# Two transformer layers: adaLN, bidirectional mLSTM with MLA, GQA, feed-forward

A Trainium2 kernel in Tile, and a series of changes to it. Each change is traced through the code, then its result is given.

The kernel runs two layers over 256 context tokens and 1024 sequence tokens: layer 0 mixes a two-direction recurrent branch with latent attention, layer 1 uses grouped-query attention, and `finish` adds the output projection and the feed-forward part. `load` issues its transfers on `nc.sync`; most weights and activations are split into a high and a low F32R part, and three matmuls per block accumulate their product in PSUM. ScalarE and VectorE move results out of PSUM, while GpSimd does elementwise work in SBUF. The `Act` tiles live in `actp`, a pool with one slot per tag, which `Slots`, `hbt` and `araw` borrow through tags of the same naming. All semaphores are generated from the tracked accesses, and a tile's slot passes on only after every accessor of that tile is done.

## The inputs

The reference program's inputs, by name, type and shape:

~~~text
x: float32 [1, 1024, 1024]
c: float32 [1, 1024]
ctx: float32 [1, 256, 1024]
c_ctx: float32 [1024]
l0_ada_w: float32 [1024, 6144]
l0_ada_b: float32 [6144]
l0_norm1: float32 [1024]
l0_w_in: float32 [1024, 2480]
l0_mla_q_norm: float32 [256]
l0_mla_w_uq: float32 [256, 768]
l0_mla_kv_norm: float32 [128]
l0_mla_w_ukv: float32 [128, 1024]
l0_ml_conv: float32 [3, 1024]
l0_ml_gate_b: float32 [16]
l0_ml_head_norm: float32 [512]
l0_w_out: float32 [1024, 1024]
l0_norm2: float32 [1024]
l0_w1: float32 [1024, 4096]
l0_w2: float32 [4096, 1024]
l1_ada_w: float32 [1024, 6144]
l1_ada_b: float32 [6144]
l1_norm1: float32 [1024]
l1_w_in: float32 [1024, 1536]
l1_q_norm: float32 [128]
l1_k_norm: float32 [128]
l1_w_out: float32 [1024, 1024]
l1_norm2: float32 [1024]
l1_w1: float32 [1024, 4096]
l1_w2: float32 [4096, 1024]
final_norm: float32 [1024]
~~~

## The kernel

This version passes the check below. Parts that the changes do not touch are left out, as marked.

~~~python
import math
from contextlib import ExitStack
import numpy as np
import concourse.bass as bass
import concourse.tile as tile
from concourse import mybir
from concourse._compat import with_exitstack
F32 = mybir.dt.float32
F32R = mybir.dt.float32r
AF = mybir.ActivationFunctionType
OP = mybir.AluOpType
AX = mybir.AxisListType
PSUM = bass.MemoryType.PSUM
DRAM = bass.MemoryType.DRAM
P = 128
D = 1024
KT = 8
CTX = 256
SEQ = 1024
T = CTX + SEQ
NTT = T // P
DFF = 4096
EPS = 1e-6
GRID_W = 64
THETA = 10000.0
NEG = -1.0e30
BLK_ALL = [(0, 256, 1), (256, 512, 0), (768, 512, 0)]
BLK_X = [(256, 512, 0), (768, 512, 0)]
def blk_of(t0):
    return 0 if t0 < 256 else (1 if t0 < 768 else 2)
VEC = {}
# ... lines 32 to 37 left out
NVEC = _off
@with_exitstack
def body(ctx: ExitStack, tc: tile.TileContext, a, out, dbg=None, mark=lambda label: None):
    nc = tc.nc
    act, dve, pool, pe = nc.scalar, nc.vector, nc.gpsimd, nc.tensor
    def load(dst, src):
        nc.sync.dma_start(dst, src)
    def dump(name, ap):
        if dbg is not None and name in dbg:
            pool.dma_start(dbg[name], ap)
    consts = ctx.enter_context(tc.tile_pool(name="consts", bufs=1))
    dram = ctx.enter_context(tc.tile_pool(name="dram", bufs=1, space=DRAM))
    actp = ctx.enter_context(tc.tile_pool(name="actp", bufs=1, reuse_waits="tile"))
    ident = consts.tile([P, P], F32, name="ident")
    load(ident, a["ident"])
    cv = consts.tile([P, KT, 2], F32, name="cv")
    load(cv, a["cvec"])
    vec = consts.tile([P, NVEC], F32, name="vec")
    load(vec, a["vecs"])
    ones = consts.tile([P, P], F32, name="ones")
    dve.memset(ones, 1.0)
    epsc = consts.tile([P, 1], F32, name="epsc")
    dve.memset(epsc, EPS)
    cs = consts.tile([P, KT, 32], F32, name="cs")
    dve.memset(cs, 0.0)
    silu_c = act.activation(cs[:, :, 0:2], cv, AF.Silu)
    def table_after(ins):
        with tc.issue_after(ins.ins):
            act.preload_act_table_set("natural_log_exp_and_others")
    table_after(silu_c)
    def V(name):
        o, w = VEC[name]
        return vec[:, o:o + w]
    mods = [consts.tile([P, 2, 48], F32, name=f"mods{i}") for i in range(2)]
    coefA = {}
    def mm3(ps, whi, wlo, xhi, xlo, start, stop):
        pe.matmul(ps, whi, xhi, start=start, stop=False)
        pe.matmul(ps, whi, xlo, start=False, stop=False)
        pe.matmul(ps, wlo, xhi, start=False, stop=stop)
    def split_w(raw, hi, lo, eng_hi=act, eng_lo=pool):
        if eng_hi is act:
            act.copy(hi, raw)
# ... lines 80 to 82 left out
    def adaln(*args, **kw):
        for _ in adaln_steps(*args, **kw):
            pass
    def adaln_small(L, g, psp, tmpp):
        w = a[f"l{L}_ada_w"]
        ps = psp.tile([P, 512], F32, name="ps_ada", tag="N", bufs=2)
        for k in range(KT):
            raw = [tmpp.tile([P, 512], F32, name="ada_raw", tag=t, bufs=n)
# ... lines 91 to 96 left out
        adaln_end(L, g, ps, psp.tile([P, 4, P], F32, name="pt_ada", tag="N", bufs=2), tmpp, "sq")
        yield
    def adaln_steps(L, g, rawp, psp, tmpp, ptag, araw=None, stag="ada_sb"):
        w = a[f"l{L}_ada_w"]
        ps = psp.tile([P, 512], F32, name="ps_ada", tag=ptag)
        for k in range(KT):
            for i in range(2):
                raw = (rawp.tile([P, 1024], F32, name="ada_raw", tag="ada_raw") if rawp is not None
                       else araw[k % 2][:, i * 1024:(i + 1) * 1024])
                load(raw, w[k * P:(k + 1) * P, g * 2048 + i * 1024:g * 2048 + (i + 1) * 1024])
                for j in (2 * i, 2 * i + 1):
                    pe.matmul(ps[32 * j:32 * j + 32, :], cs[:, k, :], raw[:, (j % 2) * 512:(j % 2) * 512 + 512],
                              start=(k == 0), stop=(k == KT - 1))
            yield
        adaln_end(L, g, ps, psp.tile([P, 4, P], F32, name="pt_ada", tag=ptag), tmpp, stag)
    def adaln_first(rawp, psp):
        w = a["l0_ada_w"].rearrange("p (w e c) -> p w e c", w=6, e=2)
        raws = {}
        def fetch(e, k):
            raws[e, k] = rawp.tile([P, 2, 512], F32, name="ada_raw", tag="ada_raw")
            load(raws[e, k], w[k * P:(k + 1) * P, 0:2, e, :])
        def mm(e, k, ps):
            for j in range(4):
                pe.matmul(ps[32 * j:32 * j + 32, :], cs[:, k, :], raws[e, k][:, j // 2, (j % 2) * 256:(j % 2) * 256 + 256],
                          start=(k == 0), stop=(k == KT - 1))
        def end(e, ps):
            sb = rawp.tile([P, 1024], F32, name="ada_sb", tag="ada_raw")[:, 0:256]
            act.copy(sb, ps)
            pt = psp.tile([P, 2, P], F32, name="pt_ada", tag="ada")
# ... lines 126 to 128 left out
            def part(ap):
                return ap.rearrange("p (w e q i) -> p e w q i", w=2, e=2, q=2)[:, e]
# ... lines 131 to 140 left out
    def adaln_end(L, g, ps, pt, tmpp, stag):
        sb = (tmpp.tile([P, 1024], F32, name="ada_sb", tag=stag)[:, 0:512] if stag == "ada_raw"
              else tmpp.tile([P, 512], F32, name="ada_sb", tag=stag, bufs=2))
# ... lines 144 to 152 left out
    def coef(L, which):
        gname, ci = (f"l{L}_norm1", 1) if which == 1 else (f"l{L}_norm2", 4)
        t = consts.tile([P, 2, 8], F32, name=f"coef{L}{which}")
# ... lines 156 to 159 left out
    def token_proj(A, tt, w, ps):
        whi, wlo = w
        m = KT // len(whi)
        for k in range(KT):
            n = ps.shape[-1]
            wh, wl = whi[k // m][:, k % m, :n], wlo[k // m][:, k % m, :n]
            pe.matmul(ps, A.hi(k, tt * P, P), wh, start=(k == 0), stop=False)
            pe.matmul(ps, A.hi(k, tt * P, P), wl, start=False, stop=False)
            pe.matmul(ps, A.lo(k, tt * P, P), wh, start=False, stop=(k == KT - 1))
    class Slots:
        def __init__(self):
            self.n = {"w_hi": 0, "w_lo": 0}
        def tile(self, shape, dt, name, tag):
            u = self.n[tag] % 2
            self.n[tag] += 1
            return actp.tile(shape, dt, name=name, tag=f"act_{tag[2:]}{u}0")
    def split_half(src, hi, lo, rawp, eng_lo=pool):
        raw = rawp.tile([P, 512], F32, name="raw", tag="raw")
# ... lines 178 to 185 left out
    def load_wmov(src, c0, n, wp, rawp, pairs=(0, 1, 2, 3), got=None):
        sv = src.rearrange("(k p) c -> p k c", p=P)
        his, los = got if got is not None else ([], [])
        for j in pairs:
            hi = wp.tile([P, 2, 512], F32R, name="w_hi", tag="w_hi")
            lo = wp.tile([P, 2, 512], F32R, name="w_lo", tag="w_lo")
            for i in range(2):
                split_half(sv[:, 2 * j + i, c0:c0 + n], hi[:, i, :n], lo[:, i, :n], rawp, eng_lo=pool if i else dve)
            his.append(hi)
            los.append(lo)
        return his, los
    def load_w256(src, c0, wp, rawp):
        sv = src.rearrange("(k p) c -> p k c", p=P)
        his, los = [], []
        for j in range(2):
            hi = wp.tile([P, 4, 256], F32R, name="w_hi", tag="w_hi")
            lo = wp.tile([P, 4, 256], F32R, name="w_lo", tag="w_lo")
# ... lines 203 to 209 left out
    def load_wsta(src, wp, rawp, eng_lo=None):
        hi = wp.tile([P, KT, P], F32R, name="w_hi", tag="w_hi")
        lo = wp.tile([P, KT, P], F32R, name="w_lo", tag="w_lo")
# ... lines 213 to 222 left out
    def rstd_small(y, ss, n, pool_):
        v = pool_.tile(list(ss.shape), F32, name="rsv")
        w = pool_.tile(list(ss.shape), F32, name="rsw")
        dve.tensor_scalar(v, ss, 1.0 / n, EPS, op0=OP.mult, op1=OP.add)
        rsqrt(y, v, w)
    def rstd_block(xk, n, psp, tmpp, ptag="N", adder=dve):
        acc = tmpp.tile([P, 512], F32, name="acc", tag="acc", bufs=1)
        first = None
        for k in range(KT):
            sq = tmpp.tile([P, 512], F32, name="sq", tag="sq", bufs=2)
# ... lines 233 to 237 left out
        ps = psp.tile([P, 512], F32, name="ps_sum", tag=ptag)
        pe.matmul(ps[:, :n], ones, acc[:, :n], start=True, stop=True)
        rs = tmpp.tile([P, 512], F32, name="rs", tag="rs", bufs=1)
        v = tmpp.tile([P, 512], F32, name="var", tag="acc", bufs=1)
        w = tmpp.tile([P, 512], F32, name="rw", tag="sq", bufs=2)
# ... lines 243 to 245 left out
    class Norm:
        def __init__(self, xk, n, psp, tmpp, adder=pool, w=512, rbufs=1):
            self.xk, self.n, self.psp, self.tmpp, self.adder, self.w, self.rbufs = xk, n, psp, tmpp, adder, w, rbufs
            self.sqs = []
        def sq(self, k):
            n = self.n
            sq = self.tmpp.tile([P, self.w], F32, name="sq", tag="sq", bufs=2)
# ... lines 253 to 260 left out
            if k == 1:
                self.acc = self.tmpp.tile([P, self.w], F32, name="acc", tag="acc", bufs=1)
            self.adder.tensor_tensor(self.acc[:, :n], (self.first if k == 1 else self.acc)[:, :n], sq[:, :n],
                                     op=OP.add)
        def squares(self, most):
            while self.sqs and most:
                k, sq = self.sqs.pop(0)
                most -= 1
                if k == 0:
                    self.ps = self.psp.tile([P, 512], F32, name="ps_sum", tag="N", bufs=2)
                pe.matmul(self.ps[:, :self.n], ones, sq[:, :self.n], start=(k == 0), stop=(k == KT - 1))
        def total(self):
# ... lines 273 to 276 left out
            else:
                ps = self.psp.tile([P, 512], F32, name="ps_sum", tag="N", bufs=2)
                pe.matmul(ps[:, :n], ones, self.acc[:, :n], start=True, stop=True)
            self.rs = tmpp.tile([P, self.w], F32, name="rs", tag="rs", bufs=self.rbufs)
            v = tmpp.tile([P, self.w], F32, name="var", tag="nu", bufs=2)
            w = tmpp.tile([P, self.w], F32, name="rw", tag="nu", bufs=2)
            act.activation(v[:, :n], ps[:, :n], AF.Identity, bias=epsc, scale=1.0 / D)
            rsqrt(self.rs[:, :n], v[:, :n], w[:, :n])
        def out(self, k, t0, cA, cB, A, lo_eng=dve):
            n = self.n
            u = self.tmpp.tile([P, self.w], F32, name="nu", tag="nu", bufs=2)
# ... lines 288 to 295 left out
    class Queue:
        def __init__(self):
            self.q = []
        def put(self, *fns):
            self.q.extend(fns)
        def step(self, n=1):
            for _ in range(min(n, len(self.q))):
                self.q.pop(0)()
        def drain(self):
            self.step(len(self.q))
    class Act:
        def __init__(self, what, halves=(0, 1), blks=(0, 1, 2)):
            self.h = {}
            for u in halves:
                for b in blks:
                    for part in ("hi", "lo"):
                        self.h[part, u, b] = actp.tile([P, 4, BLK_ALL[b][1]], F32R, name=f"{what}_{part}{u}{b}",
# ... lines 313 to 319 left out
        def hi(self, k, t0, n):
            return self.at("hi", k, t0, n)
        def lo(self, k, t0, n):
            return self.at("lo", k, t0, n)
        def half(self, part, u, t0, n):
            b = blk_of(t0)
            o = t0 - BLK_ALL[b][0]
            return self.h[part, u, b][:, :, o:o + n]
    def dump_act(name, A):
        if dbg is not None and name in dbg:
            s0 = T - dbg[name].shape[-1]
            for (part, u, b), t in A.h.items():
                if part == "hi":
                    b0, n, _ = BLK_ALL[b]
                    pool.dma_start(dbg[name][:, 4 * u:4 * u + 4, b0 - s0:b0 - s0 + n], t.bitcast(F32))
    xt_d = a["xT"].rearrange("(k p) t -> p k t", p=P)
    LNS = math.log(float(128 ** -0.5))
    SIG = [1, 0] + list(range(9, 1, -1))
    og_d = dram.tile([NTT, P, 512], F32, name="og_d")
    rows_d = dram.tile([2, NTT * 8, P], F32, name="rows_d")
    H1 = Act("hA")
    mid = ExitStack()
    lv = mid.enter_context(tc.tile_pool(name="lv", bufs=1, side="right", reuse_waits="tile"))
    col = lv.tile([P, 2, NTT, 6, 4], F32, name="col")
    dec = lv.tile([P, NTT, 2, 4], F32, name="dec")
    lnsc = lv.tile([P, 1], F32, name="lnsc")
    dve.memset(lnsc, LNS)
    misc = lv.tile([P, NTT, 416], F32, name="misc")
    w0s = ExitStack()
    w0p = w0s.enter_context(tc.tile_pool(name="w0p", bufs=4, reuse_waits="tile"))
    w0raw = w0s.enter_context(tc.tile_pool(name="w0raw", bufs=4, reuse_waits="tile"))
    sm = ExitStack()
    gat = sm.enter_context(tc.tile_pool(name="gatp", bufs=1, reuse_waits="tile")).tile([P, NTT, 16], F32, name="gat")
    psp = sm.enter_context(tc.tile_pool(name="psP", bufs=3, space=PSUM, reuse_waits="tile"))
    def p_misc(tts):
        for tt in tts:
            ps = psp.tile([P, 512], F32, name="ps_m", tag="A")
# ... lines 357 to 359 left out
    with ExitStack() as s:
        rawp = s.enter_context(tc.tile_pool(name="ada_rawp", bufs=8, reuse_waits="tile"))
        nps = s.enter_context(tc.tile_pool(name="ps0", bufs=2, space=PSUM, reuse_waits="tile"))
        mark("ada0")
        xinp = s.enter_context(tc.tile_pool(name="xinp", bufs=3, reuse_waits="tile"))
        nrm = s.enter_context(tc.tile_pool(name="nrm", bufs=1, reuse_waits="tile"))
        xin = {}
        def x_load(i):
            xin[i] = xinp.tile([P, KT, 256], F32, name="xb", tag="xb")
            load(xin[i], xt_d[:, :, 256 * i:256 * i + 256])
# ... lines 370 to 374 left out
        def x_mod(i, nm, ks=range(KT)):
            r = 1 if i == 0 else 0
            for k in ks:
                nm.out(k, 256 * i, coefA[(0, 1)][:, r, :], mods[0][:, r, 0:8], H1)
        coefA[(0, 1)] = consts.tile([P, 2, 8], F32, name="coef01")
# ... lines 380 to 386 left out
        ps = [nps.tile([P, 256], F32, name="ps_ada", tag="ada") for e in range(2)]
# ... lines 388 to 419 left out
    with ExitStack() as s:
        s.enter_context(sm)
        tmpp = s.enter_context(tc.tile_pool(name="w0tmp", bufs=2, reuse_waits="tile"))
        gp = s.enter_context(tc.tile_pool(name="gp", bufs=1, reuse_waits="tile"))
        gps = s.enter_context(tc.tile_pool(name="gps", bufs=2, space=PSUM, reuse_waits="tile"))
        gpad = gp.tile([P, NTT, P], F32, name="gpad", tag="g0")
# ... lines 426 to 429 left out
        jmat = gp.tile([P, P], F32, name="jmat")
        load(jmat, a["jmat"])
        onec = gp.tile([64, 1], F32, name="onec")
        dve.memset(onec, 1.0)
        GI = gp.tile([P, T], F32, name="GI")
        GF = gp.tile([64, T], F32, name="GF")
        pool.memset(GI, 0.0)
        pool.memset(GF, 0.0)
        for c0 in range(0, NTT, 4):
            n = min(4, NTT - c0)
            pf = gps.tile([P, 4, P], F32, name="pf")
            pb = gps.tile([P, 4, P], F32, name="pb")
# ... lines 442 to 454 left out
        def ch(ap):
            return ap.rearrange("p (c t) -> p c t", t=P)
        dve.tensor_scalar(gi, gi, gbi, None, op0=OP.add)
        dve.tensor_scalar(GF, GF, gbf, None, op0=OP.add)
        t1 = gp.tile([64, T], F32, name="g_t1")
# ... lines 460 to 466 left out
        reset = gp.tile([64, T], F32, name="reset", tag="g0")
        pool.memset(reset, 1.0)
        pool.memset(ch(reset)[:, :, 0:1], 0.0)
        b = gp.tile([64, T], F32, name="g_b")
        dve.tensor_tensor_scan(b, reset, GF, 0.0, op0=OP.mult, op1=OP.add)
        mx = gp.tile([64, T + 1], F32, name="g_m")
        pool.memset(mx[:, 0:1], 0.0)
        dve.tensor_tensor_scan(mx[:, 1:T + 1], GF, gi, 0.0, op0=OP.add, op1=OP.max)
        QA = gp.tile([P, T], F32, name="QA")
        QB = gp.tile([P, T], F32, name="QB")
# ... lines 477 to 486 left out
        d1 = gp.tile([64, NTT, 1], F32, name="g_d1")
        dve.tensor_tensor(d1, mprev, nMe, op=OP.add)
        act.activation(d1, d1, AF.Exp)
        d2 = gp.tile([64, NTT, 2, 4], F32, name="g_d2")
# ... lines 491 to 493 left out
        ones64 = gp.tile([64, P], F32, name="ones64")
        pool.memset(ones64, 1.0)
        pd = gps.tile([P, 80], F32, name="pd", bufs=1)
        pe.matmul(pd, ones64, d2.rearrange("p c d h -> p (c d h)"), start=True, stop=True)
        dve.tensor_copy(dec.rearrange("p c d h -> p (c d h)"), pd)
        colb = gp.tile([P, NTT, 6, 4], F32, name="colb")
        for c in range(NTT):
            pq = gps.tile([P, 3, P], F32, name="pq", tag="pf")
# ... lines 502 to 507 left out
        pj = gps.tile([P, NTT * 24], F32, name="pj", tag="pb")
        pe.matmul(pj, jmat, colb.rearrange("p c q h -> p (c q h)"), start=True, stop=True)
        dve.tensor_copy(col[:, 1].rearrange("p c q h -> p (c q h)"), pj)
        for d in range(2):
            pr = gps.tile([P, P], F32, name="prow", tag="pf")
            cr = gp.tile([P, 80], F32, name="colr", bufs=2)
            pool.tensor_copy(cr.rearrange("p (c q h) -> p c q h", c=NTT, q=2), col[:, d, :, 1:4:2, :])
            pe.transpose(pr[0:80, :], cr, ident)
            rw = gp.tile([P, P], F32, name="rows", bufs=2)
# ... lines 517 to 519 left out
        lst = lp.tile([P, NTT, 2], F32, name="mst", bufs=1)
        lrs = lp.tile([P, NTT, 2], F32, name="mrst", bufs=1)
        for tt in range(NTT):
            for i, (c0, n) in enumerate(((0, 256), (256, 128))):
                sq = lp.tile([P, 256], F32, name="msq", bufs=2)
# ... lines 525 to 531 left out
        ckt = lp.tile([P, 2, NTT, 16], F32, name="ckt", bufs=1)
        load(ckt, a["tab_kpe"])
        x0, x1 = misc[:, :, 384:400], misc[:, :, 400:416]
        kt_ = [lp.tile([P, NTT, 16], F32, name=f"kpt{i}", bufs=1) for i in range(4)]
# ... lines 536 to 541 left out
        hn = tmpp.tile([P, 512], F32, name="hn", bufs=1)
        load(hn, a["l0_ml_head_norm"].rearrange("(o f) -> o f", o=1).to_broadcast([P, 512]))
        for tt in range(NTT):
            ps = psp.tile([P, 512], F32, name="ps_o", tag="A")
            token_proj(H1, tt, w, ps)
            og = tmpp.tile([P, 512], F32, name="og", tag="og")
# ... lines 548 to 551 left out
    dump("dec", dec)
    mlx = ExitStack()
    mlp = mlx.enter_context(tc.tile_pool(name="mlp", bufs=1, side="right", reuse_waits="tile"))
    qk = mlp.tile([P, 8, T], F32, name="qk")
    vaug = mlp.tile([P, NTT, 4, 129], F32, name="vaug")
    pool.memset(vaug[:, :, :, 128:129], 1.0)
    with ExitStack() as s:
        psp = s.enter_context(tc.tile_pool(name="psP2", bufs=3, space=PSUM, reuse_waits="tile"))
        tmpp = s.enter_context(tc.tile_pool(name="w0tmp2", bufs=1, reuse_waits="tile"))
        mark("p_qk")
        cvo = VEC["conv"][0]
        for ft in range(8):
            fhi, flo = load_wsta(a["w0_qk"][ft], w0p, w0raw)
            pre = tmpp.tile([P, T + 4], F32, name="pre", tag="pre", bufs=1)
            for c in (0, 257, 258, T + 3):
                pool.memset(pre[:, c:c + 1], 0.0)
            for (t0, n, r) in BLK_ALL:
                ps = psp.tile([P, 512], F32, name="ps_q", tag="A")
# ... lines 570 to 584 left out
        for tt in range(NTT):
            ps = psp.tile([P, 512], F32, name="ps_v", tag="A")
# ... lines 587 to 594 left out
    with ExitStack() as s:
        mp = s.enter_context(tc.tile_pool(name="mlw", bufs=1, reuse_waits="tile"))
        masks = mp.tile([P, 2, P], F32, name="masks")
        load(masks, a["masks"])
        wk_ = s.enter_context(tc.tile_pool(name="mwork", bufs=2, reuse_waits="tile"))
        hbt = [actp.tile([P, n // P, 4, P], F32, name=f"hb{b}", tag=f"act_hi0{b}")
               for b, (t0, n, r) in enumerate(BLK_ALL)]
        araw = [actp.tile([P, 2048], F32, name=f"araw{i}", tag=f"act_lo0{i + 1}") for i in range(2)]
        def hb(n):
            b = blk_of(n * P)
            return hbt[b][:, n - BLK_ALL[b][0] // P]
        C = [mp.tile([P, 4, 129], F32, name=f"C{d}") for d in range(2)]
        mps = s.enter_context(tc.tile_pool(name="mps", bufs=1, space=PSUM, reuse_waits="tile"))
        visited = set()
        def decays(c, d):
            cl = col[:, d, c]
            src = rows_d[d, c * 8:c * 8 + 8].rearrange("(o q h) t -> o q h t", o=1, q=2)
            bd = wk_.tile([P, 4, P], F32, name="bd", bufs=3)
            load(bd, src[:, 0].to_broadcast([P, 4, P]))
            bq = None
            if c > 0:
                bq = wk_.tile([P, 4, P], F32, name="bq", bufs=3)
                load(bq, src[:, 1].to_broadcast([P, 4, P]))
            Dm = wk_.tile([P, 4, P], F32, name="Dm", bufs=3)
# ... lines 619 to 623 left out
        def intra(c, d, Dm, bq):
# ... lines 625 to 627 left out
            pS = mps.tile([P, 4, P], F32, name="pS", tag="S")
            for h in range(4):
                pe.matmul(pS[:, h, :], qk[:, 4 + h, tsl], qk[:, h, tsl], start=True, stop=True)
            St = wk_.tile([P, 4, P], F32, name="St")
            dve.tensor_tensor(St, pS, Dm, op=OP.mult)
            qs = wk = None
            if c > 0:
                qs = wk_.tile([P, 4, P], F32, name="qs")
                pool.tensor_tensor(qs, bq, qk[:, 0:4, tsl], op=OP.mult)
            if c < NTT - 1:
                pk = mps.tile([P, 4, P], F32, name="pk", tag="pk")
                for h in range(4):
                    pe.transpose(pk[:, h, :], qk[:, 4 + h, tsl], ident)
                wk = wk_.tile([P, 4, P], F32, name="wk")
# ... lines 642 to 644 left out
        def mstep(c, d, St, qs, wk):
            n = c if d == 0 else SIG[c]
            cl = col[:, d, c]
            num = [mps.tile([P, 2, 129], F32, name="num", tag="num", bufs=2) for _ in range(2)]
# ... lines 649 to 653 left out
            dn = wk_.tile([P, 4], F32, name="dn")
# ... lines 655 to 657 left out
            if c < NTT - 1:
                for u in range(2):
                    up = mps.tile([P, 2, 129], F32, name="up", tag="up", bufs=2)
# ... lines 661 to 682 left out
        def readout(n):
            og = wk_.tile([P, 512], F32, name="og_in", bufs=2)
            load(og, og_d[n])
            ss = wk_.tile([P, 4], F32, name="ss")
            sq = wk_.tile([P, 4, P], F32, name="rsq", tag="Dm", bufs=3)
            for h in range(4):
                act.activation(sq[:, h, :], hb(n)[:, h, :], AF.Square, accum_out=ss[:, h:h + 1])
            rr = wk_.tile([P, 4], F32, name="rr")
# ... lines 691 to 695 left out
        def readout_t(n, y, psp, tag, bufs):
            py = psp.tile([P, 4, P], F32, name="py", tag=tag, bufs=bufs)
            for h in range(4):
                pe.transpose(py[:, h, :], y[:, h, :], ident)
            mh, ml = mix.half("hi", 1, n * P, P), mix.half("lo", 1, n * P, P)
            act.copy(mh, py)
            dve.tensor_tensor(ml, py, mh.bitcast(F32), op=OP.subtract)
# ... lines 703 to 727 left out
    def attn_pools(s):
        spp = s.enter_context(tc.tile_pool(name="attp", bufs=4, reuse_waits="tile"))
        sp = s.enter_context(tc.tile_pool(name="att", bufs=1, reuse_waits="tile"))
        ps = s.enter_context(tc.tile_pool(name="attps", bufs=1, space=PSUM, reuse_waits="tile"))
        return sp, spp, ps
    def rsums(sp, sm, rsum):
        if sm.shape[-1] > 1:
            tot = sp.tile([P, 2], F32, name="tot", bufs=2)
# ... lines 736 to 739 left out
    def attention(sp, spp, ps, units, nk_of, pre, q_of, k_of, v_of, post, fresh_keys=None):
        at = {}
        def put(t, order, fn):
            at.setdefault(t, []).append((order, len(at.setdefault(t, [])), fn))
        def plan(u, ta):
            nk = nk_of(u)
            ch = [(0, 256)] if nk == 256 else [(1024, 256), (0, 512), (512, 512)]
            m = len(ch)
            S = {}
            def open_():
                S["mx"] = sp.tile([P, 2, 3], F32, name="mxs", bufs=3)
                S["nm"] = sp.tile([P, 2], F32, name="nm", bufs=3)
                S["sm"] = sp.tile([P, 2, 3], F32, name="sm", bufs=3)
                S["q"] = q_of(u)
                S["k"] = k_of(u)
                sb = ps.tile([P, 2, 256], F32, name="sb", tag="S", bufs=7)
# ... lines 756 to 768 left out
            def piece(qi, i):
                S[qi, i] = ps.tile([P, 512], F32, name="st", tag="S", bufs=7)
# ... lines 771 to 774 left out
            def ex(qi, i):
                if i == 0:
                    S["p", qi] = spp.tile([P, T], F32, name="pt")
                k0, n = ch[i]
                act.activation(S["p", qi][:, k0:k0 + n], S[qi, i], AF.Exp, bias=S["nm"][:, qi:qi + 1],
                               accum_out=S["sm"][:, qi, i:i + 1])
            nkt = nk // P
            ng = nkt // 2
            def tr(g):
                tp = ps.tile([P, 2, 256], F32, name="tp", tag="S", bufs=7)
# ... lines 785 to 788 left out
                hi = sp.tile([P, 2, 256], F32R, name="phi", bufs=2)
                lo = sp.tile([P, 2, 256], F32R, name="plo", bufs=2)
# ... lines 791 to 793 left out
            def pv(g):
                if g == 0:
                    S["o"] = ps.tile([P, 256], F32, name="o", tag="O", bufs=1)
                hi, lo = S.pop(("g", g))
                for kk in range(2):
                    ops = v_of(u, 2 * g + kk)
                    for idx, (v, w) in enumerate(ops):
                        pe.matmul(S["o"], v, (hi if w == 0 else lo)[:, kk, :], start=(g == 0 and kk == 0 and idx == 0),
                                  stop=(g == ng - 1 and kk == 1 and idx == len(ops) - 1))
            late = fresh_keys is not None and u[1] == 0 and u[0] % 2 == 0
            put(ta - (3 if fresh_keys else 2), -1, lambda: pre(u))
            if late:
                put(ta, 1.5, lambda: fresh_keys(u))
            put(ta, 2.5 if late else 1, open_)
            if m == 1:
                for qi in range(2):
                    put(ta + 1, 3, lambda qi=qi: ex(qi, 0))
                end = ta + 1
                tb = ta + 3
            else:
                for j, (qi, i) in enumerate(((0, 1), (0, 2), (1, 1), (1, 2))):
                    put(ta + 1 + j, 1, lambda qi=qi, i=i: piece(qi, i))
                for qi in range(2):
                    for i in range(3):
                        put(ta + 3 + 2 * qi + i // 2, 3, lambda qi=qi, i=i: ex(qi, i))
                end = ta + 5
                tb = ta + 7
            return S, end, tb, ng, tr, pv
        ta, tb_free = 3, 0
        for u in units:
            S, end, tb, ng, tr, pv = plan(u, ta)
            tb = max(tb, tb_free)
            for g in range(ng):
# ... lines 827 to 834 left out
    with ExitStack() as s:
        mp = s.enter_context(tc.tile_pool(name="mla", bufs=1, reuse_waits="tile"))
        lat = mp.tile([P, 3, 2, T], F32R, name="lat")
        kop = [mp.tile([P, 2, T], F32R, name=f"kop{i}") for i in range(2)]
        sp, spp, ps = attn_pools(s)
        wp = s.enter_context(tc.tile_pool(name="mlaw", bufs=1, reuse_waits="tile"))
        st_ = {}
        def q_weights(h):
            if h == 8:
                return
            wq = wp.tile([P, 2, P], F32, name="uq_raw")
            load(wq, a["w0_uq"][h])
            whi = wp.tile([P, 2, P], F32R, name="uq_hi")
            wlo = wp.tile([P, 2, P], F32R, name="uq_lo")
            split_w(wq, whi, wlo)
            st_["w", h] = (whi, wlo)
        units = [(h, t0) for h in range(8) for t0 in range(0, T, 256)]
        def tab_slice(i):
            if i < len(units):
                t0 = units[i][1]
                st_["tab", i] = wp.tile([P, 256], F32, name="tab")
                load(st_["tab", i], a["tab_mla"][units[i][0] % 2, :, t0:t0 + 256])
        wr = spp.tile([P, 2, 8, 64], F32, name="ukv_raw", tag="pt")
        load(wr, a["w0_ukv"])
        uhi = mp.tile([P, 2, 8, 64], F32R, name="ukv_hi")
        ulo = mp.tile([P, 2, 8, 64], F32R, name="ukv_lo")
        split_w(wr, uhi, ulo)
        q_weights(0)
        tab_slice(0)
        gq, gkv = V("q_norm"), V("kv_norm")
        for t0 in range(0, NTT, 2):
            pl = ps.tile([P, 4, P], F32, name="pl", tag="S", bufs=7)
            pl2 = ps.tile([P, 4, P], F32, name="pl2", tag="S", bufs=7)
            for u in range(2):
                tt = t0 + u
                pe.transpose(pl[:, u, :], misc[:, tt, 0:128], ident)
                pe.transpose(pl[:, 2 + u, :], misc[:, tt, 128:256], ident)
                pe.transpose(pl2[:, u, :], misc[:, tt, 256:384], ident)
                pe.transpose(pl2[0:96, 2 + u, :], misc[:, tt, 320:416], ident)
            tsl = slice(t0 * P, (t0 + 2) * P)
            for i, (src, g) in enumerate(((pl[:, 0:2, :], gq[:, 0:1]), (pl[:, 2:4, :], gq[:, 1:2]),
                                          (pl2[:, 0:2, :], gkv[:, 0:1]))):
                src = src.rearrange("p u t -> p (u t)")
                act.activation(lat[:, i, 0, tsl], src, AF.Copy, scale=g)
                dve.scalar_tensor_tensor(lat[:, i, 1, tsl], src, g, lat[:, i, 0, tsl].bitcast(F32),
                                         op0=OP.mult, op1=OP.subtract)
            src = pl2[64:96, 2:4, :].rearrange("p u t -> p (u t)")
            for kp, o in ((kop[0], 64), (kop[0], 96), (kop[1], 0), (kop[1], 32)):
                act.copy(kp[o:o + 32, 0, tsl], src)
                dve.tensor_tensor(kp[o:o + 32, 1, tsl], src, kop[0][64:96, 0, tsl].bitcast(F32), op=OP.subtract)
        for n, y in outs:
            readout_t(n, y, ps, "S", 7)
        mix.h.update(Act("mix", halves=(0,)).h)
        mark("mla")
        mid.close()
        mp = s.enter_context(tc.tile_pool(name="mla2", bufs=1, reuse_waits="tile"))
        rsm = mp.tile([P, NTT, 8], F32, name="rsm")
        def fresh_keys(u):
            h = u[0]
            for (k0, n, r) in BLK_ALL:
                pk = ps.tile([P, 512], F32, name="pkn", tag="S", bufs=7)
                wh, wl = [w[:, 0, h:h + 2, :].rearrange("p h e -> p (h e)") for w in (uhi, ulo)]
                mm3(pk[:, :n], wh, wl, lat[:, 2, 0, k0:k0 + n], lat[:, 2, 1, k0:k0 + n], True, True)
                for i in range(2):
                    o = slice(64 * i, 64 * i + 64)
                    act.copy(kop[i][o, 0, k0:k0 + n], pk[o, :n])
                    dve.tensor_tensor(kop[i][o, 1, k0:k0 + n], pk[o, :n], kop[i][o, 0, k0:k0 + n].bitcast(F32),
                                      op=OP.subtract)
        def pre(u):
            h, t0 = u
            whi, wlo = st_["w", h]
            n = 256
            pq = ps.tile([P, n], F32, name="pq_", tag="S", bufs=7)
            for k in range(2):
                mm3(pq, whi[:, k, :], wlo[:, k, :], lat[:, k, 0, t0:t0 + n], lat[:, k, 1, t0:t0 + n], k == 0, k == 1)
            qf = sp.tile([P, n], F32, name="qf")
            dve.tensor_tensor(qf, pq, st_.pop(("tab", units.index(u))), op=OP.mult)
            tab_slice(units.index(u) + 1)
            if t0 == T - 256:
                q_weights(h + 1)
            qhi = sp.tile([P, n], F32R, name="qhi", bufs=2)
            qlo = sp.tile([P, n], F32R, name="qlo", bufs=2)
            act.copy(qhi, qf)
            pool.tensor_tensor(qlo, qf, qhi.bitcast(F32), op=OP.subtract)
            st_[u] = (qhi, qlo)
        def values(h):
            vt = mp.tile([P, NTT, 4, P], F32R, name="vt", tag="vt")
            st_["v"] = vt
            for tt in range(NTT):
                pv_ = ps.tile([P, 4, 64], F32, name="pv_", tag="S", bufs=7)
# ... lines 925 to 929 left out
                dve.tensor_tensor(vt[:, tt, :, 64:128], pv_, vt[:, tt, :, 0:64].bitcast(F32), op=OP.subtract)
        def v_of(u, kt):
            h, t0 = u
            if h % 4 == 0 and t0 == 0 and kt == 0:
# ... lines 934 to 936 left out
        def post(u, o, sm):
            h, t0 = u
            if h % 2 == 0 and t0 == 0:
                st_["o"] = mp.tile([P, T], F32, name="op_", tag="op_", bufs=1)
# ... lines 941 to 943 left out
            th = sp.tile([P, 256], F32, name="oth")
# ... lines 945 to 947 left out
            if h % 2 == 1:
                pr = ps.tile([P, 2, P], F32, name="pr", tag="S", bufs=7)
                for v in range(2):
                    ex = sp.tile([P, 2, 64], F32, name="ex", bufs=2)
                    dve.tensor_copy(ex, rsm[:, t0 // P + v, h - 1:h + 1].unsqueeze(2).to_broadcast([P, 2, 64]))
                    pe.transpose(pr[:, v, :], ex.rearrange("p a b -> p (a b)"), ident)
                of = sp.tile([P, 256], F32, name="of")
                dve.tensor_tensor(of, op_[:, cs_], pr.rearrange("p u t -> p (u t)"), op=OP.mult)
                hi, lo = mix.hi(h // 2, t0, 256), mix.lo(h // 2, t0, 256)
                act.copy(hi, of)
                pool.tensor_tensor(lo, of, hi.bitcast(F32), op=OP.subtract)
        attention(sp, spp, ps, units, lambda u: 256 if u[1] == 0 else T,
                  pre, lambda u: st_.pop(u), lambda u: (kop[u[0] % 2][:, 0], kop[u[0] % 2][:, 1]), v_of, post, fresh_keys)
    dump_act("mix", mix)
    def open_finish(side):
        s = ExitStack()
        tp = s.enter_context(tc.tile_pool(name="ft", bufs=2, side=side, reuse_waits="tile"))
        wA = (Slots() if side == "right" else
              s.enter_context(tc.tile_pool(name="wA", bufs=2, side=side, reuse_waits="tile")))
        rawp = s.enter_context(tc.tile_pool(name="fraw", bufs=4, side=side, reuse_waits="tile"))
        return s, tp, wA, rawp
    def finish(L, M, x_src, blk_ids, wout, w1, w2, pools, before_last, tail, after, behind, aside=()):
# ... lines 970 to 976 left out
        with ExitStack() as s:
            psp = s.enter_context(tc.tile_pool(name="psF", bufs=3, space=PSUM, reuse_waits="tile"))
            ws = [load_wsta(wout[0], wA, rawp)]
            xp = s.enter_context(tc.tile_pool(name="xTp", bufs=1, side="right" if L else "left", reuse_waits="tile"))
            xb = {b: xp.tile([P, KT, BLK_ALL[b][1]], F32, name=f"xT{b}") for b in blk_ids}
            def xk(b, t0, n):
                o = t0 - BLK_ALL[b][0]
                return lambda k: xb[b][:, k, o:o + n]
            x_src(xb[blk_ids[0]], blk_ids[0])
            H = Act.__new__(Act)
            H.h = {}
            def norm_tail(nm, b, t0, n, r):
                def total():
                    if t0 == BLK_ALL[b][0]:
                        H.h.update(Act(f"hF{L}", blks=(b,)).h)
                    nm.total()
                bg.put(total, *[lambda k=k: nm.out(k, t0, cA[:, r, :], cB[:, r, :], H) for k in range(KT)])
            with ExitStack() as s1:
                wp = s1.enter_context(tc.tile_pool(name="wop", bufs=6, reuse_waits="tile"))
# ... lines 996 to 999 left out
                for b, t0, n, r in cut:
                    x = xk(b, t0, n)
                    nm = Norm(x, n, psp, tp, adder=dve)
                    for ft in range(8):
                        whi, wlo = ws[ft]
                        p = psp.tile([P, 512], F32, name="p_wo", tag="A")
# ... lines 1006 to 1015 left out
            hp = hs2.enter_context(tc.tile_pool(name="fh", bufs=1, reuse_waits="tile"))
            wp = hs2.enter_context(tc.tile_pool(name="fw2", bufs=2, reuse_waits="tile"))
            hp2 = hs.enter_context(tc.tile_pool(name="fh2", bufs=1, side="left" if L else "right", reuse_waits="tile"))
            F, wa = {}, {}
            def phA_load(f):
                wa[f] = load_wsta(w1[f], wA, rawp, eng_lo=pool)
                bhi = wp.tile([P, D], F32R, name="w2_hi")
                blo = wp.tile([P, D], F32R, name="w2_lo")
# ... lines 1024 to 1027 left out
                ghi = pool_.tile([P, T], F32R, name=f"g_hi{f % 3}")
                glo = pool_.tile([P, T], F32R, name=f"g_lo{f % 3}")
                F[f] = (bhi, blo, ghi, glo)
            def phA_mm(f, blks):
                ahi, alo = wa[f]
                _, _, ghi, glo = F[f]
                for (b, t0, n, r) in blks:
                    p = psp.tile([P, 512], F32, name="p_a", tag="A")
# ... lines 1036 to 1038 left out
                    t = tp.tile([P, 512], F32, name="relu", tag="nu", bufs=2)
# ... lines 1040 to 1043 left out
            def phA(f):
                phA_load(f)
                phA_mm(f, blks)
            def phB1(fs, d, b, t0, n, r):
                p = psp.tile([P, 512], F32, name="p_b", tag="B")
# ... lines 1049 to 1055 left out
            NF = DFF // P
# ... lines 1057 to 1093 left out
    xsp = dram.tile([P, KT, SEQ], F32, name="xsp")
    H = Act.__new__(Act)
# ... lines 1096 to 1099 left out
    def before_l1():
# ... lines 1101 to 1103 left out
        nx["v32"] = ls1.enter_context(tc.tile_pool(name="gqav", bufs=1, side="right", reuse_waits="tile")).tile(
# ... lines 1105 to 1113 left out
    def gains(tb):
        gr = tb.tile([P, 2, P], F32, name="gr")
        load(gr[:, 0, :], a["l1_q_norm"].rearrange("(o f) -> o f", o=1).to_broadcast([P, P]))
        load(gr[:, 1, :], a["l1_k_norm"].rearrange("(o f) -> o f", o=1).to_broadcast([P, P]))
        return gr
    def sumsq(src3, nh, dst):
        for h in range(nh):
            sq = tp.tile([P, P], F32, name="gsq", tag="acc", bufs=1)
            act.activation(sq, src3[:, h, :], AF.Square, accum_out=dst[:, h:h + 1])
    def tables(i, tt, gr, tmp):
        g4 = gr[:, i, :].rearrange("p (a j f) -> p a j f", a=2, j=2)
        cst = tmp.tile([P, 2, 64], F32, name="cst")
        load(cst, a["tab_gqa"][tt])
        c3 = cst[:, 0, :].rearrange("p (a f) -> p a f", a=2)
        s3 = cst[:, 1, :].rearrange("p (a f) -> p a f", a=2)
        t = tmp.tile([P, 2, 2, 2, 32], F32, name="gtb", bufs=2)
        for j in range(2):
            pool.tensor_tensor(t[:, 0, :, j, :], g4[:, :, j, :], c3, op=OP.mult)
            pool.tensor_tensor(t[:, 1, :, j, :], g4[:, :, 1 - j, :], s3, op=OP.mult)
        return t
    def rope(src, nh, t, dst):
        u = tp.tile([P, 4, P], F32, name="ru", tag="nu", bufs=2)
        w = tp.tile([P, 4, P], F32, name="rw_", tag="sq", bufs=2)
        cb = t[:, 0].rearrange("p a j f -> p (a j f)").unsqueeze(1).to_broadcast([P, nh, P])
        dve.tensor_tensor(u[:, :nh, :], src, cb, op=OP.mult)
        s4 = src.rearrange("p h (a j f) -> p h a j f", a=2, j=2)
        w4 = w[:, :nh, :].rearrange("p h (a j f) -> p h a j f", a=2, j=2)
        u4 = u[:, :nh, :].rearrange("p h (a j f) -> p h a j f", a=2, j=2)
        d4 = dst.rearrange("p h (a j f) -> p h a j f", a=2, j=2)
        for j in range(2):
            sb = t[:, 1, :, j, :].unsqueeze(1).to_broadcast([P, nh, 2, 32])
            dve.tensor_tensor(w4[:, :, :, j, :], s4[:, :, :, 1 - j, :], sb, op=OP.mult)
            pool.tensor_tensor(d4[:, :, :, j, :], u4[:, :, :, j, :], w4[:, :, :, j, :],
                               op=OP.subtract if j == 0 else OP.add)
    def kv_l1(bg, psp, xp):
        mark("l1kv")
        kT = nx["kT"] = ls1.enter_context(tc.tile_pool(name="gqak", bufs=1, side="right", reuse_waits="tile")).tile(
            [P, 2, 2, T], F32R, name="kT")
        with ExitStack() as s:
            tb = s.enter_context(tc.tile_pool(name="ktab", bufs=1, reuse_waits="tile"))
            tmp = s.enter_context(tc.tile_pool(name="ktmp", bufs=2, reuse_waits="tile"))
            gr = gains(tb)
            kst = tb.tile([P, NTT, 2], F32, name="kst")
            def values(tt):
                p = psp.tile([P, 512], F32, name="p_v", tag="A")
                token_proj(H, tt, nx["w"], p[:, :256])
                act.copy(nx["v32"][:, tt, :], p[:, :256])
                bg.step(3)
            def keys(tt):
                p = psp.tile([P, 512], F32, name="p_k", tag="A")[:, :256]
                token_proj(H, tt, ([wk[:, 0]], [wk[:, 1]]), p)
                ktok = tmp.tile([P, 2, P], F32, name="ktok", bufs=4)
                k3 = p.rearrange("p (h e) -> p h e", h=2)
                sumsq(k3, 2, kst[:, tt, :])
                if tt < 2:
                    dve.tensor_tensor(ktok, k3, gr[:, 1, :].unsqueeze(1).to_broadcast([P, 2, P]), op=OP.mult)
                else:
                    rope(k3, 2, tables(1, tt - 2, gr, tmp), ktok)
                krs = tmp.tile([P, 2], F32, name="krs")
                rstd_small(krs, kst[:, tt, :], 128, tmp)
                for h in range(2):
                    dve.tensor_scalar(ktok[:, h, :], ktok[:, h, :], krs[:, h:h + 1], None, op0=OP.mult)
                turn.append((tt, ktok))
                if len(turn) > 2:
                    turned(*turn.pop(0))
                bg.step(2)
            def turned(tt, ktok):
                pk = psp.tile([P, 512], F32, name="p_kt", tag="B")[:, :256].rearrange("p (h e) -> p h e", h=2)
                for h in range(2):
                    pe.transpose(pk[:, h, :], ktok[:, h, :], ident)
                tsl = slice(tt * P, (tt + 1) * P)
                act.copy(kT[:, :, 0, tsl], pk)
                dve.tensor_tensor(kT[:, :, 1, tsl], pk, kT[:, :, 0, tsl].bitcast(F32), op=OP.subtract)
            turn = []
            for tt in range(6):
                values(tt)
                if tt == 2:
                    wk = xp.tile([P, 2, KT, 256], F32R, name="wk", tag="xT1")
# ... lines 1192 to 1202 left out
    def x_input(dst, b):
        t0, n, r = BLK_ALL[b]
        load(dst, xt_d[:, :, t0:t0 + n])
# ... lines 1206 to 1208 left out
    with ExitStack() as s:
        gp = s.enter_context(tc.tile_pool(name="gqaq", bufs=1, side="right", reuse_waits="tile"))
        qtok = gp.tile([P, 8, 8, P], F32, name="qtok")
        with ExitStack() as s1:
            w1x = s1.enter_context(tc.tile_pool(name="w1x", bufs=2, reuse_waits="tile"))
            tb = s1.enter_context(tc.tile_pool(name="gtab", bufs=1, reuse_waits="tile"))
            tmp = s1.enter_context(tc.tile_pool(name="gtmp", bufs=2, reuse_waits="tile"))
            psp = s1.enter_context(tc.tile_pool(name="psG", bufs=8, space=PSUM, reuse_waits="tile"))
            gr = gains(tb)
            qst = tb.tile([P, 8, 8], F32, name="qst")
            mark("l1q")
            slots = Slots()
            w = load_wmov(a["l1_w_in"], 0, 512, wA, rawp, (0, 1))
            w = load_wmov(a["l1_w_in"], 0, 512, w1x, rawp, (2, 3), w)
            for g in range(2):
                for tt in range(8):
                    if g == 0 and tt == 4:
                        wn = load_wmov(a["l1_w_in"], 512, 512, slots, rawp, (0, 1))
                    p = psp.tile([P, 512], F32, name="p_q", tag="A")
# ... lines 1228 to 1231 left out
                    qrs = tmp.tile([P, 4], F32, name="qrs")
                    rstd_small(qrs, qs_, 128, tmp)
                    dve.tensor_scalar(qrs, qrs, float(128 ** -0.5), None, op0=OP.mult)
                    qd = qtok[:, tt, 4 * g:4 * g + 4, :]
                    rope(q3, 4, tables(0, tt, gr, tmp), qd)
                    pool.tensor_tensor(qd, qd, qrs.unsqueeze(2).to_broadcast([P, 4, P]), op=OP.mult)
                if g == 0:
                    w = load_wmov(a["l1_w_in"], 512, 512, wA, rawp, (2, 3), wn)
# ... lines 1240 to 1245 left out
        gp = s.enter_context(tc.tile_pool(name="gqa2", bufs=1, reuse_waits="tile"))
        rsm = gp.tile([P, 8, 8], F32, name="rsm1")
        st_ = {}
        def pre(u):
            h, t0 = u
            if t0 == 0 and h % 4 == 0:
                kv = h // 4
                vv = gp.tile([P, 2, NTT, P], F32R, name="vv", tag="vv", bufs=2)
                src = v32[:, :, kv * P:(kv + 1) * P]
                act.copy(vv[:, 0], src)
                pool.tensor_tensor(vv[:, 1], src, vv[:, 0].bitcast(F32), op=OP.subtract)
                st_["v", kv] = vv
            pq = ps.tile([P, 2, P], F32, name="pqt", tag="S", bufs=7)
            for v in range(2):
                pe.transpose(pq[:, v, :], qtok[:, t0 // P + v, h, :], ident)
            qhi = sp.tile([P, 256], F32R, name="qhi", bufs=3)
            qlo = sp.tile([P, 256], F32R, name="qlo", bufs=3)
            pqf = pq.rearrange("p u t -> p (u t)")
            act.copy(qhi, pqf)
            dve.tensor_tensor(qlo, pqf, qhi.bitcast(F32), op=OP.subtract)
            st_[u] = (qhi, qlo)
        def v_of(u, kt):
            vv = st_["v", u[0] // 4]
            return [(vv[:, 0, kt, :], 0), (vv[:, 0, kt, :], 1), (vv[:, 1, kt, :], 0)]
        def post(u, o, sm):
            h, t0 = u
            rsums(sp, sm, rsm[:, t0 // P:t0 // P + 2, h])
            pr = ps.tile([P, 2, P], F32, name="pr", tag="S", bufs=7)
            for v in range(2):
                pe.transpose(pr[:, v, :], rsm[:, t0 // P + v, h:h + 1].to_broadcast([P, P]), ident)
            rb = sp.tile([P, 256], F32, name="rb", bufs=1)
            act.copy(rb, pr.rearrange("p u t -> p (u t)"))
            of = sp.tile([P, 256], F32, name="of", bufs=2)
# ... lines 1279 to 1287 left out
    def x_spilled(dst, b):
        t0, n, r = BLK_ALL[b]
        load(dst, xsp[:, :, t0 - CTX:t0 - CTX + n])
# ... lines 1291 to 1331 left out
def _tiles_kf(w):
    k, f = w.shape
    return w.reshape(k // P, P, f // P, P).transpose(2, 1, 0, 3)
# ... lines 1335 to 1375 left out
def kernel(**inputs):
# ... lines 1377 to 1381 left out
    for name, arr in data.items():
        arrays[f"in_{name}_dram"] = arr
        aps[name] = nc.dram_tensor(f"in_{name}_dram", arr.shape, mybir.dt.from_np(arr.dtype), kind="ExternalInput").ap()
    out = nc.dram_tensor("out_0_dram", (D, SEQ), F32, kind="ExternalOutput").ap()
# ... lines 1386 to 1390 left out
~~~

## The check

Each version is built for the chip and then run in the instruction-level simulator with its race detector on. The run must end, and the outputs must be finite and agree with the reference within bounds. A version can fail by a data race (a PSUM bank conflict among them), a semaphore race, a deadlock, NaN or inf, wrong values, a read of memory that it has not written, or a refusal by the build. The simulator fills memory that was never written with NaN and refuses most reads of bytes that still belong to an earlier tile. Tile gives a tile its slot at its first write; tiles of one tag take their slots in the order in which the code first writes them, while other ready work may be reordered; a deadlock over slots is found when the kernel is built.

## Change 1, to the kernel above

This one passes the check and is taken as given; a later change starts from it.

~~~diff
--- before.py
+++ after.py
@@ -346,8 +346,8 @@
     dve.memset(lnsc, LNS)
     misc = lv.tile([P, NTT, 416], F32, name="misc")
     w0s = ExitStack()
-    w0p = w0s.enter_context(tc.tile_pool(name="w0p", bufs=4, reuse_waits="tile"))
-    w0raw = w0s.enter_context(tc.tile_pool(name="w0raw", bufs=4, reuse_waits="tile"))
+    w0p = w0s.enter_context(tc.tile_pool(name="w0p", bufs=4, side="right", reuse_waits="tile"))
+    w0raw = w0s.enter_context(tc.tile_pool(name="w0raw", bufs=4, side="right", reuse_waits="tile"))
     sm = ExitStack()
     gat = sm.enter_context(tc.tile_pool(name="gatp", bufs=1, reuse_waits="tile")).tile([P, NTT, 16], F32, name="gat")
     psp = sm.enter_context(tc.tile_pool(name="psP", bufs=3, space=PSUM, reuse_waits="tile"))
@@ -551,7 +551,7 @@
     dump("col", col)
     dump("dec", dec)
     mlx = ExitStack()
-    mlp = mlx.enter_context(tc.tile_pool(name="mlp", bufs=1, side="right", reuse_waits="tile"))
+    mlp = mlx.enter_context(tc.tile_pool(name="mlp", bufs=1, reuse_waits="tile"))
     qk = mlp.tile([P, 8, T], F32, name="qk")
     vaug = mlp.tile([P, NTT, 4, 129], F32, name="vaug")
     pool.memset(vaug[:, :, :, 128:129], 1.0)
@@ -1162,7 +1162,7 @@
             def keys(tt):
                 p = psp.tile([P, 512], F32, name="p_k", tag="A")[:, :256]
                 token_proj(H, tt, ([wk[:, 0]], [wk[:, 1]]), p)
-                ktok = tmp.tile([P, 2, P], F32, name="ktok", bufs=4)
+                ktok = tmp.tile([P, 2, P], F32, name="ktok")
                 k3 = p.rearrange("p (h e) -> p h e", h=2)
                 sumsq(k3, 2, kst[:, tt, :])
                 if tt < 2:
@@ -1217,13 +1217,10 @@
             gr = gains(tb)
             qst = tb.tile([P, 8, 8], F32, name="qst")
             mark("l1q")
-            slots = Slots()
-            w = load_wmov(a["l1_w_in"], 0, 512, wA, rawp, (0, 1))
-            w = load_wmov(a["l1_w_in"], 0, 512, w1x, rawp, (2, 3), w)
             for g in range(2):
+                w = load_wmov(a["l1_w_in"], g * 512, 512, wA, rawp, (0, 1))
+                w = load_wmov(a["l1_w_in"], g * 512, 512, w1x, rawp, (2, 3), w)
                 for tt in range(8):
-                    if g == 0 and tt == 4:
-                        wn = load_wmov(a["l1_w_in"], 512, 512, slots, rawp, (0, 1))
                     p = psp.tile([P, 512], F32, name="p_q", tag="A")
                     token_proj(H, tt + 2, w, p)
                     q3 = p.rearrange("p (h e) -> p h e", h=4)
@@ -1235,8 +1232,6 @@
                     qd = qtok[:, tt, 4 * g:4 * g + 4, :]
                     rope(q3, 4, tables(0, tt, gr, tmp), qd)
                     pool.tensor_tensor(qd, qd, qrs.unsqueeze(2).to_broadcast([P, 4, P]), op=OP.mult)
-                if g == 0:
-                    w = load_wmov(a["l1_w_in"], 512, 512, wA, rawp, (2, 3), wn)
         dump("qtok", qtok)
         dump("kT", kT)
         fs_.close()
~~~

## Change 2, on top of change 1

This one passes the check and is taken as given; some later changes start from it.

~~~diff
--- before.py
+++ after.py
@@ -101,8 +101,11 @@
         ps = psp.tile([P, 512], F32, name="ps_ada", tag=ptag)
         for k in range(KT):
             for i in range(2):
-                raw = (rawp.tile([P, 1024], F32, name="ada_raw", tag="ada_raw") if rawp is not None
-                       else araw[k % 2][:, i * 1024:(i + 1) * 1024])
+                if rawp is not None:
+                    raw = rawp.tile([P, 1024], F32, name="ada_raw", tag="ada_raw")
+                else:
+                    raw = araw[0]
+                    araw.append(araw.pop(0))
                 load(raw, w[k * P:(k + 1) * P, g * 2048 + i * 1024:g * 2048 + (i + 1) * 1024])
                 for j in (2 * i, 2 * i + 1):
                     pe.matmul(ps[32 * j:32 * j + 32, :], cs[:, k, :], raw[:, (j % 2) * 512:(j % 2) * 512 + 512],
@@ -599,7 +602,10 @@
         wk_ = s.enter_context(tc.tile_pool(name="mwork", bufs=2, reuse_waits="tile"))
         hbt = [actp.tile([P, n // P, 4, P], F32, name=f"hb{b}", tag=f"act_hi0{b}")
                for b, (t0, n, r) in enumerate(BLK_ALL)]
-        araw = [actp.tile([P, 2048], F32, name=f"araw{i}", tag=f"act_lo0{i + 1}") for i in range(2)]
+        araw = []
+        for i, n in ((0, 1), (1, 2), (2, 2)):
+            at_ = actp.tile([P, n, 1024], F32, name=f"araw{i}", tag=f"act_lo0{i}")
+            araw += [at_[:, j, :] for j in range(n)]
         def hb(n):
             b = blk_of(n * P)
             return hbt[b][:, n - BLK_ALL[b][0] // P]
@@ -737,7 +743,7 @@
         else:
             tot = sm[:, :, 0]
         dve.reciprocal(rsum, tot)
-    def attention(sp, spp, ps, units, nk_of, pre, q_of, k_of, v_of, post, fresh_keys=None):
+    def attention(sp, spp, ps, units, nk_of, pre, q_of, k_of, v_of, post, fresh_keys=None, late=()):
         at = {}
         def put(t, order, fn):
             at.setdefault(t, []).append((order, len(at.setdefault(t, [])), fn))
@@ -800,11 +806,11 @@
                     for idx, (v, w) in enumerate(ops):
                         pe.matmul(S["o"], v, (hi if w == 0 else lo)[:, kk, :], start=(g == 0 and kk == 0 and idx == 0),
                                   stop=(g == ng - 1 and kk == 1 and idx == len(ops) - 1))
-            late = fresh_keys is not None and u[1] == 0 and u[0] % 2 == 0
+            new_keys = fresh_keys is not None and u[1] == 0 and u[0] % 2 == 0
             put(ta - (3 if fresh_keys else 2), -1, lambda: pre(u))
-            if late:
+            if new_keys:
                 put(ta, 1.5, lambda: fresh_keys(u))
-            put(ta, 2.5 if late else 1, open_)
+            put(ta, 2.5 if new_keys else 1, open_)
             if m == 1:
                 for qi in range(2):
                     put(ta + 1, 3, lambda qi=qi: ex(qi, 0))
@@ -819,6 +825,8 @@
                 end = ta + 5
                 tb = ta + 7
             return S, end, tb, ng, tr, pv
+        for t, fn in late:
+            put(t, 4, fn)
         ta, tb_free = 3, 0
         for u in units:
             S, end, tb, ng, tr, pv = plan(u, ta)
@@ -862,29 +870,29 @@
         q_weights(0)
         tab_slice(0)
         gq, gkv = V("q_norm"), V("kv_norm")
-        for t0 in range(0, NTT, 2):
-            pl = ps.tile([P, 4, P], F32, name="pl", tag="S", bufs=7)
-            pl2 = ps.tile([P, 4, P], F32, name="pl2", tag="S", bufs=7)
-            for u in range(2):
-                tt = t0 + u
-                pe.transpose(pl[:, u, :], misc[:, tt, 0:128], ident)
-                pe.transpose(pl[:, 2 + u, :], misc[:, tt, 128:256], ident)
-                pe.transpose(pl2[:, u, :], misc[:, tt, 256:384], ident)
-                pe.transpose(pl2[0:96, 2 + u, :], misc[:, tt, 320:416], ident)
-            tsl = slice(t0 * P, (t0 + 2) * P)
-            for i, (src, g) in enumerate(((pl[:, 0:2, :], gq[:, 0:1]), (pl[:, 2:4, :], gq[:, 1:2]),
-                                          (pl2[:, 0:2, :], gkv[:, 0:1]))):
-                src = src.rearrange("p u t -> p (u t)")
-                act.activation(lat[:, i, 0, tsl], src, AF.Copy, scale=g)
-                dve.scalar_tensor_tensor(lat[:, i, 1, tsl], src, g, lat[:, i, 0, tsl].bitcast(F32),
-                                         op0=OP.mult, op1=OP.subtract)
-            src = pl2[64:96, 2:4, :].rearrange("p u t -> p (u t)")
-            for kp, o in ((kop[0], 64), (kop[0], 96), (kop[1], 0), (kop[1], 32)):
-                act.copy(kp[o:o + 32, 0, tsl], src)
-                dve.tensor_tensor(kp[o:o + 32, 1, tsl], src, kop[0][64:96, 0, tsl].bitcast(F32), op=OP.subtract)
-        for n, y in outs:
-            readout_t(n, y, ps, "S", 7)
-        mix.h.update(Act("mix", halves=(0,)).h)
+        kx = spp.tile([P, NTT, 4, 32], F32, name="kx", tag="pt")
+        for t0, nt in ((0, 2), (2, 4), (6, 4)):
+            act.copy(kx[:, t0:t0 + nt], misc[:, t0:t0 + nt, 384:416].unsqueeze(2).to_broadcast([P, nt, 4, 32]))
+            tsl = slice(t0 * P, (t0 + nt) * P)
+            for i, g in ((0, gq[:, 0:1]), (1, gq[:, 1:2]), (2, gkv[:, 0:1]), (3, None)):
+                pl = ps.tile([P, 4, P], F32, name="pl", tag="S", bufs=7)
+                for u in range(nt):
+                    src = (misc[:, t0 + u, i * P:(i + 1) * P] if i < 3 else
+                           kx[:, t0 + u].rearrange("p r f -> p (r f)"))
+                    pe.transpose(pl[:, u, :], src, ident)
+                src = pl[:, 0:nt, :].rearrange("p u t -> p (u t)")
+                if i < 3:
+                    act.activation(lat[:, i, 0, tsl], src, AF.Copy, scale=g)
+                    dve.scalar_tensor_tensor(lat[:, i, 1, tsl], src, g, lat[:, i, 0, tsl].bitcast(F32),
+                                             op0=OP.mult, op1=OP.subtract)
+                else:
+                    for kp, o in ((kop[0], slice(64, 128)), (kop[1], slice(0, 64))):
+                        act.copy(kp[o, 0, tsl], src[o])
+                        dve.tensor_tensor(kp[o, 1, tsl], src[o], kp[o, 0, tsl].bitcast(F32), op=OP.subtract)
+        def mix_ready():
+            mix.h.update(Act("mix", halves=(0,)).h)
+        late = [(10 + 4 * i, lambda n=n, y=y: readout_t(n, y, ps, "S", 7)) for i, (n, y) in enumerate(outs)]
+        late.append((10 + 4 * len(outs), mix_ready))
         mark("mla")
         mid.close()
         mp = s.enter_context(tc.tile_pool(name="mla2", bufs=1, reuse_waits="tile"))
@@ -957,7 +965,7 @@
                 act.copy(hi, of)
                 pool.tensor_tensor(lo, of, hi.bitcast(F32), op=OP.subtract)
         attention(sp, spp, ps, units, lambda u: 256 if u[1] == 0 else T,
-                  pre, lambda u: st_.pop(u), lambda u: (kop[u[0] % 2][:, 0], kop[u[0] % 2][:, 1]), v_of, post, fresh_keys)
+                  pre, lambda u: st_.pop(u), lambda u: (kop[u[0] % 2][:, 0], kop[u[0] % 2][:, 1]), v_of, post, fresh_keys, late)
     dump_act("mix", mix)
     def open_finish(side):
         s = ExitStack()
~~~

## Change 3, to the kernel above

~~~diff
--- before.py
+++ after.py
@@ -1162,7 +1162,7 @@
             def keys(tt):
                 p = psp.tile([P, 512], F32, name="p_k", tag="A")[:, :256]
                 token_proj(H, tt, ([wk[:, 0]], [wk[:, 1]]), p)
-                ktok = tmp.tile([P, 2, P], F32, name="ktok", bufs=4)
+                ktok = tmp.tile([P, 2, P], F32, name="ktok")
                 k3 = p.rearrange("p (h e) -> p h e", h=2)
                 sumsq(k3, 2, kst[:, tt, :])
                 if tt < 2:
@@ -1174,7 +1174,7 @@
                 for h in range(2):
                     dve.tensor_scalar(ktok[:, h, :], ktok[:, h, :], krs[:, h:h + 1], None, op0=OP.mult)
                 turn.append((tt, ktok))
-                if len(turn) > 2:
+                if len(turn) > 1:
                     turned(*turn.pop(0))
                 bg.step(2)
             def turned(tt, ktok):
@@ -1235,8 +1235,6 @@
                     qd = qtok[:, tt, 4 * g:4 * g + 4, :]
                     rope(q3, 4, tables(0, tt, gr, tmp), qd)
                     pool.tensor_tensor(qd, qd, qrs.unsqueeze(2).to_broadcast([P, 4, P]), op=OP.mult)
-                if g == 0:
-                    w = load_wmov(a["l1_w_in"], 512, 512, wA, rawp, (2, 3), wn)
         dump("qtok", qtok)
         dump("kT", kT)
         fs_.close()
~~~

The change gives `ktok` two buffers instead of four, calls `turned` once two entries are in `turn`, and removes the `load_wmov` call after the first `g` pass. Two things are to be checked: whether each `ktok` is transposed before its slot is needed again, and whether `token_proj` reads columns 512 to 1023 of `l1_w_in` through `w` when `g` is 1.

`tmp` is opened with `bufs=2`, so `ktok` has two slots. `keys(0)` leaves one entry in `turn`. `keys(1)` makes it two, and `turned` pops entry 0, whose two `pe.transpose` calls are the last readers of that tile. The `ktok` of `keys(2)` is first written after them in the code, so its slot wait ends with work that stands earlier. This place holds.

Before the `g` loop, `w` is built from columns 0 to 511: pairs 0 and 1 through `wA`, pairs 2 and 3 through `w1x`, appended to the same lists. At `g == 0 and tt == 4`, `wn` gets fresh lists with pairs 0 and 1 of columns 512 to 1023. The deleted statement was the one that bound `w` to those lists, completed with pairs 2 and 3.

When `g` is 1, `token_proj(H, tt + 2, w, p)` therefore multiplies the same tokens by columns 0 to 511 again. The result goes to `qtok[:, tt, 4 * g:4 * g + 4, :]`, so heads 4 to 7 carry the queries of heads 0 to 3. Nothing deadlocks or races; layer 1's attention output is finite and wrong.

Verdict: it gives wrong values.

Result: the version gave wrong values.

~~~text
output 0 (1, 1024, 1024): relative error 9.393e-02 (under 2e-2 is asked for); farthest at (0, 156, 378): -13.275548934936523 for -7.769996643066406
~~~

## Change 4, on top of change 2

~~~diff
--- before.py
+++ after.py
@@ -1182,7 +1182,7 @@
                 for h in range(2):
                     dve.tensor_scalar(ktok[:, h, :], ktok[:, h, :], krs[:, h:h + 1], None, op0=OP.mult)
                 turn.append((tt, ktok))
-                if len(turn) > 2:
+                if len(turn) > 1:
                     turned(*turn.pop(0))
                 bg.step(2)
             def turned(tt, ktok):
@@ -1225,10 +1225,13 @@
             gr = gains(tb)
             qst = tb.tile([P, 8, 8], F32, name="qst")
             mark("l1q")
+            slots = Slots()
+            w = load_wmov(a["l1_w_in"], 0, 512, wA, rawp, (0, 1))
+            w = load_wmov(a["l1_w_in"], 0, 512, w1x, rawp, (2, 3), w)
             for g in range(2):
-                w = load_wmov(a["l1_w_in"], g * 512, 512, wA, rawp, (0, 1))
-                w = load_wmov(a["l1_w_in"], g * 512, 512, w1x, rawp, (2, 3), w)
                 for tt in range(8):
+                    if g == 0 and tt == 4:
+                        wn = load_wmov(a["l1_w_in"], 512, 512, slots, rawp, (0, 1))
                     p = psp.tile([P, 512], F32, name="p_q", tag="A")
                     token_proj(H, tt + 2, w, p)
                     q3 = p.rearrange("p (h e) -> p h e", h=4)
@@ -1240,6 +1243,8 @@
                     qd = qtok[:, tt, 4 * g:4 * g + 4, :]
                     rope(q3, 4, tables(0, tt, gr, tmp), qd)
                     pool.tensor_tensor(qd, qd, qrs.unsqueeze(2).to_broadcast([P, 4, P]), op=OP.mult)
+                if g == 0:
+                    w = load_wmov(a["l1_w_in"], 512, 512, wA, rawp, (2, 3), wn)
         dump("qtok", qtok)
         dump("kT", kT)
         fs_.close()
~~~

The change calls `turned` once two entries are in `turn`, and loads the second `l1_w_in` column group partly through `Slots` during the first `g` pass and partly through `wA` after it. Two things are to be checked: whether the `actp` slots behind `wn` are free of live readers when they are written, and whether `turned` releases each `ktok` before its slot is needed again.

`Slots.tile` maps `w_hi` and `w_lo` to the tags `act_hi00`, `act_hi10`, `act_lo00` and `act_lo10`. Pairs `(0, 1)` ask for each once, and a `[P, 2, 512]` tile takes 4 KiB per partition, as does a `[P, 4, 256]` block 0 tile of `Act`. In the loop, `token_proj(H, tt + 2, w, p)` starts at token 256, where `blk_of` returns 1 or 2. Block 0 is read in `kv_l1` for `tt` 0 and 1, before the loop. The writes of `wn` wait for those readers, and none of them needs `wn`, so no circle forms.

`load_wmov(a["l1_w_in"], 512, 512, wA, rawp, (2, 3), wn)` appends to `wn`'s lists, giving four pairs of columns 512 to 1023. It reuses the `wA` slots of the first pass's pairs 0 and 1, whose eight trips precede it.

`ktok` has two slots. `keys(1)` brings `turn` to two entries and calls `turned` for tile 0, so both transposes of `ktok` 0 stand before `keys(2)` first writes its own. Each later trip likewise frees one slot before the next is taken.

Verdict: it passes the check.

Result: the version passed the check.

## Change 5, on top of change 2

~~~diff
--- before.py
+++ after.py
@@ -602,10 +602,8 @@
         wk_ = s.enter_context(tc.tile_pool(name="mwork", bufs=2, reuse_waits="tile"))
         hbt = [actp.tile([P, n // P, 4, P], F32, name=f"hb{b}", tag=f"act_hi0{b}")
                for b, (t0, n, r) in enumerate(BLK_ALL)]
-        araw = []
-        for i, n in ((0, 1), (1, 2), (2, 2)):
-            at_ = actp.tile([P, n, 1024], F32, name=f"araw{i}", tag=f"act_lo0{i}")
-            araw += [at_[:, j, :] for j in range(n)]
+        araw = [actp.tile([P, n, 1024], F32, name=f"araw{i}", tag=f"act_lo0{i}")[:, j, :]
+                for i, n in ((0, 1), (1, 2), (2, 2)) for j in range(n)]
         def hb(n):
             b = blk_of(n * P)
             return hbt[b][:, n - BLK_ALL[b][0] // P]
@@ -1182,7 +1180,7 @@
                 for h in range(2):
                     dve.tensor_scalar(ktok[:, h, :], ktok[:, h, :], krs[:, h:h + 1], None, op0=OP.mult)
                 turn.append((tt, ktok))
-                if len(turn) > 2:
+                if len(turn) > 1:
                     turned(*turn.pop(0))
                 bg.step(2)
             def turned(tt, ktok):
~~~

The change builds `araw` in one comprehension that calls `actp.tile` for each entry and slices it, and calls `turned` once two entries are in `turn`. Two things are to be checked: whether every `araw` entry keeps a slot of its own across the repeated loads in `adaln_steps`, and whether each `ktok` is transposed before its slot is needed again.

`adaln_steps` takes `raw = araw[0]` and rotates the list, so load m = 2k + i of its first call uses entry m % 5. The comprehension evaluates `actp.tile` for every `j`: entries 1 and 2 are separate tiles of tag `act_lo01`, entries 3 and 4 separate tiles of `act_lo02`. `actp` has `bufs=1`.

Entry 1, written at k = 0, i = 1, takes the only `act_lo01` slot. Entry 2, first written at k = 1, i = 0, waits until entry 1 is released, which needs all of entry 1's accessors. One of them is load 6, at k = 3, i = 0. Its matmuls accumulate into `ps` partitions 0 to 63, behind the k = 1, i = 0 matmuls on those partitions, and these read entry 2. Entry 2 waits for entry 1 and entry 1 for entry 2. Entries 3 and 4 close the same circle: the matmuls of load 8 (k = 4) stand behind those of load 4 (k = 2).

For `ktok`, `turned` transposes tile 0 inside `keys(1)`, before `keys(2)` needs a slot, so two slots suffice there. The `araw` tags alone leave no schedule that can be built.

Verdict: it deadlocks.

Result: the version deadlocked.

~~~text
DeadlockException: Deadlock detected!
Tile araw1_2659 (needed by I-2813, InstDMACopy from kernel.py::44) is waiting for a slot of tag 'act_lo01' of pool 'actp' (bufs=1); all of that tag's slots are held by araw1_2658.
Tile araw2_2661 (needed by I-2877, InstDMACopy from kernel.py::44) is waiting for a slot of tag 'act_lo02' of pool 'actp' (bufs=1); all of that tag's slots are held by araw2_2660.
If the tiles on a line above must be live at the same time, raise bufs= for their tag or give some of them another tag.
  line 1387, in kernel: with tile.TileContext(nc) as tc:
~~~
